# A change to a kernel

A Trainium2 kernel in Tile. Each change is traced through the code before it is run; then its result is given, and at the end why.

## The inputs

From the reference program:

~~~python
D_MODEL = 2048
BATCH = 1
SEQ = 256
DEPTH = 1
MIX_W = D_MODEL
DN_HEADS = 8
DN_HEAD_DIM = MIX_W // (2 * DN_HEADS)
DN_W = DN_HEADS * DN_HEAD_DIM
SB_HEADS = 8
SB_HEAD_DIM = MIX_W // (2 * SB_HEADS)
SB_W = SB_HEADS * SB_HEAD_DIM
CONV_K = 4
DN_CHUNK = 64
SB_BLOCK = 128
D_FF = ((8 * D_MODEL // 3 + 255) // 256) * 256
PLE_DIM = 256
RMS_EPS = 1e-6
L2_EPS = 1e-6
IN_SIZES = (DN_W, DN_W, DN_W, DN_W, DN_HEADS, DN_HEADS, SB_W, SB_W, SB_W)
IN_COLS = sum(IN_SIZES)
IN_SPLITS = tuple(int(s) for s in np.cumsum(IN_SIZES)[:-1])
kernel_name = "hybrid_deltanet_stickbreaking_macaron_block"
_drawn_inputs = setup_inputs
def setup_inputs(seed: int = 0) -> dict:
    key = jax.random.key(seed)
    ks = jax.random.split(key, 24)
    f32 = jnp.float32
    nrm = lambda k, shape, fan_in: jax.random.normal(k, shape, f32) * (fan_in ** -0.5)
    gain = lambda k, shape: 1.0 + 0.02 * jax.random.normal(k, shape, f32)
    dt = jnp.exp(jax.random.uniform(ks[20], (DEPTH, DN_HEADS), f32, np.log(1e-3), np.log(1e-1)))
    return {
        "x": jax.random.normal(ks[0], (BATCH, SEQ, D_MODEL), f32),
        "p": jax.random.normal(ks[1], (DEPTH, BATCH, SEQ, PLE_DIM), f32),
        "ffn1_norm": gain(ks[2], (DEPTH, D_MODEL)),
        "ffn1_w_gu": nrm(ks[3], (DEPTH, D_MODEL, 2 * D_FF), D_MODEL),
        "ffn1_w_down": nrm(ks[4], (DEPTH, D_FF, D_MODEL), D_FF),
        "mix_norm": gain(ks[5], (DEPTH, D_MODEL)),
        "w_in": nrm(ks[6], (DEPTH, D_MODEL, IN_COLS), D_MODEL),
        "dn_conv": nrm(ks[7], (DEPTH, CONV_K, 3 * DN_W), CONV_K),
        "dn_a_log": jnp.log(jax.random.uniform(ks[8], (DEPTH, DN_HEADS), f32, 1.0, 16.0)),
        "dn_dt_bias": dt + jnp.log(-jnp.expm1(-dt)),
        "dn_out_norm": gain(ks[9], (DEPTH, DN_HEAD_DIM)),
        "w_out": nrm(ks[10], (DEPTH, MIX_W, D_MODEL), MIX_W),
        "ffn2_norm": gain(ks[11], (DEPTH, D_MODEL)),
        "ffn2_w_gu": nrm(ks[12], (DEPTH, D_MODEL, 2 * D_FF), D_MODEL),
        "ffn2_w_down": nrm(ks[13], (DEPTH, D_FF, D_MODEL), D_FF),
        "ple_norm": gain(ks[14], (DEPTH, D_MODEL)),
        "ple_w_gate": nrm(ks[15], (DEPTH, D_MODEL, D_MODEL), D_MODEL),
        "ple_w_proj": nrm(ks[16], (DEPTH, PLE_DIM, D_MODEL), PLE_DIM),
        "final_norm": gain(ks[17], (D_MODEL,)),
    }
def setup_inputs(seed=0):
    import zlib
    import numpy as np
    out = dict(_drawn_inputs(seed))
    spreads = {}
    factors = {'ffn1_norm': 6.215,
     'mix_norm': 3.966,
     'dn_out_norm': 22.244,
     'ffn2_norm': 22.129,
     'ple_norm': 200.0,
     'final_norm': 22.538,
     'ple_w_gate': 30.872,
     'p': 8.0,
     'ple_w_proj': 8.0}
    for name, (base, spread) in spreads.items():
        noise = np.random.default_rng([zlib.crc32(name.encode()), seed]).standard_normal(out[name].shape)
        drawn = base * np.exp(spread * noise) if base else spread * noise
        out[name] = __import__('jax').numpy.asarray(drawn.astype(out[name].dtype))
    for name, factor in factors.items():
        out[name] = (out[name] * factor).astype(out[name].dtype)
    return out
~~~

## The kernel

This version passes the check below. Parts that the changes do not touch are left out, as marked.

~~~python
from contextlib import ExitStack
import numpy as np
import concourse.bass as bass
import concourse.tile as tile
from concourse import mybir
from concourse._compat import with_exitstack
from concourse.masks import make_identity
F32 = mybir.dt.float32
F32R = mybir.dt.float32r
AF = mybir.ActivationFunctionType
ALU = mybir.AluOpType
AX = mybir.AxisListType
P = 128
T = 256
D = 2048
DFF = 5632
NB = 512
KD = D // P
KF = DFF // P
H = 8
LEAD = 2
PARTS = ((0, 6), (6, 11))
NS = 2
W_IN_ORDER = (2, 0, 4, 3, 1, 5, 8, 10, 12, 9, 11, 13, 6, 7)
EPS = 1e-6
QSCALE = P ** -0.5
@with_exitstack
def block_kernel(ctx, tc, a, out):
    nc = tc.nc
    PSUM = bass.MemoryType.PSUM
    cp = ctx.enter_context(tc.tile_pool(name="cp", bufs=1))
    wp = ctx.enter_context(tc.tile_pool(name="wp", bufs=1))
    act = ctx.enter_context(tc.tile_pool(name="act", bufs=1))
    sm = ctx.enter_context(tc.tile_pool(name="sm", bufs=1))
    ps = ctx.enter_context(tc.tile_pool(name="ps", bufs=1, space=PSUM))
    def mm_ps(name):
        return ps.tile([P, NB], F32, tag="mm", name=name, bufs=4)
    def mx_ps(name):
        return ps.tile([P, NB], F32, tag="mx", name=name, bufs=4)
    lanes = Lanes(3)
    dr = ctx.enter_context(tc.tile_pool(name="dr", bufs=1, space=bass.MemoryType.DRAM))
    def weight_pair(src, pool=wp, bufs=3, parts=1):
        raw = wp.tile([P, 2, NB], F32, tag="raw", name="raw", bufs=4)
        hi = pool.tile([P, 2, NB], F32R, tag="whi", name="whi", bufs=bufs)
        lo = pool.tile([P, 2, NB], F32R, tag="wlo", name="wlo", bufs=bufs)
        for i in range(parts):
            j = slice(2 * i // parts, 2 * (i + 1) // parts)
            nc.sync.dma_start(out=raw[:, j, :], in_=src[:, j, :])
        for i in range(parts):
            j = slice(2 * i // parts, 2 * (i + 1) // parts)
            nc.scalar.copy(hi[:, j, :], raw[:, j, :])
            nc.vector.tensor_tensor(out=lo[:, j, :], in0=raw[:, j, :], in1=hi[:, j, :], op=ALU.subtract)
        return hi, lo
    order, split, done = [], [], [0, 0]
    def next_weights():
        ahead = min(LEAD, done[1] // 2)
        while done[0] < len(order):
            kind, src = order[done[0]]
            if kind != "load" and sum(k == kind for k, _ in split) > (ahead if kind == "pair" else 1):
                break
            done[0] += 1
            if kind == "load":
                src.load()
            elif kind == "sum":
                split.append((kind, next(src.sums)))
            else:
                split.append((kind, weight_pair(src, parts=2 if not done[1] and not split else 1)))
        done[1] += 1
        return split.pop(0)[1]
    def accumulate(outs, xs, nk):
        for g in range(nk // 2):
            whi, wlo = next_weights()
            for j in range(2):
                k = 2 * g + j
                xh, xl = xs(k)
                for t in range(2):
                    c = slice(t * P, (t + 1) * P)
                    st, sp = k == 0, k == nk - 1
                    nc.tensor.matmul(outs[t], xh[:, c], whi[:, j, :], start=st, stop=False)
                    nc.tensor.matmul(outs[t], xh[:, c], wlo[:, j, :], start=False, stop=False)
                    nc.tensor.matmul(outs[t], xl[:, c], whi[:, j, :], start=False, stop=sp)
            lanes.step()
    def products(ps_t, t, xs, ws, n):
        for g, (whi, wlo) in enumerate(ws):
            for j in range(2):
                k = 2 * g + j
                xh, xl = xs(k)
                c = slice(t * P, (t + 1) * P)
                nc.tensor.matmul(ps_t, xh[:, c], whi[:, j, n], start=k == 0, stop=False)
                nc.tensor.matmul(ps_t, xh[:, c], wlo[:, j, n], start=False, stop=False)
                nc.tensor.matmul(ps_t, xl[:, c], whi[:, j, n], start=False, stop=k == 2 * len(ws) - 1)
    zero = act.tile([P, NB], F32, tag="junk", name="zero", bufs=1)
    nc.vector.memset(zero[:, 0:P], 0.0)
    idle = mx_ps("idle")
    for _ in range(8):
        nc.tensor.matmul(idle[:, 0:P], zero[:, 0:P], zero[:, 0:P], start=True, stop=True)
    fill = sm.tile([P, 64], F32, tag="fill", name="fill")
    nc.gpsimd.memset(fill, 0.0)
    gains = cp.tile([P, 4, KD], F32, tag="gains", name="gains")
    nc.scalar.dma_start(out=gains, in_=a["gains"])
    h = act.tile([P, 2, D], F32, tag="h", name="h")
    ident = cp.tile([P, P], F32, tag="ident", name="ident")
    make_identity(nc, ident)
    mhalf = cp.tile([P, 2 * H], F32, tag="mhalf", name="mhalf")
    nc.vector.memset(mhalf, -0.5)
    warm = cp.tile([P, 16], F32, tag="warm", name="warm")
    nc.scalar.copy(warm, mhalf)
    def new_nT():
        hi = [act.tile([P, 4, T], F32R, tag="nTh", name="nTh", bufs=4) for _ in range(4)]
        lo = [act.tile([P, 4, T], F32R, tag="nTl", name="nTl", bufs=4) for _ in range(4)]
        return hi, lo
    def picker(hi, lo):
        return lambda k: (hi[k // 4][:, k % 4, :], lo[k // 4][:, k % 4, :])
    def split_scaled(hi, lo, src, gain):
        nc.scalar.activation(hi, src, AF.Copy, scale=gain)
        nc.vector.scalar_tensor_tensor(out=lo, in0=src, scalar=gain, in1=hi.bitcast(F32),
                                       op0=ALU.mult, op1=ALU.subtract)
    def transposed(src, dst):
        scr = dr.tile([P, 2, 4, P], F32, tag="scr", name="scr", bufs=2)
        tmp = [act.tile([P, 4, P], F32, tag="nat", name="tb", bufs=4) for _ in range(2)]
        for t in range(2):
            nc.vector.transpose(tmp[t].rearrange("p c (j x) -> p c j x", j=4),
                                src(t).rearrange("p (j c x) -> p c j x", j=4, c=4))
        yield
        for t in range(2):
# ... lines 126 to 131 left out
        yield
    def norm_block_behind(nT, which, j, tmp):
        hi, lo = nT
        yield
        tT = tmp()
        yield from transposed(lambda t: h[:, t, block(j)], tT)
        for kk in range(4):
            split_scaled(*(n[j][:, kk, :].rearrange("p (t q y) -> p (t q) y", t=2, q=4) for n in (hi, lo)),
                         tT[:, :, :, 32 * kk:32 * kk + 32].rearrange("p t q y -> p (t q) y"),
                         gains[:, which, 4 * j + kk:4 * j + kk + 1])
            if kk == 1:
                yield
    def norm_block(nT, which, j, tmp):
        if j < 3:
            lanes.add(0, norm_block_behind(nT, which, j, tmp))
            return
        hi, lo = nT
        for kk in range(2):
            tr = mx_ps("tr_n")
            for q in range(2):
                k = 4 * j + 2 * kk + q
                for t in range(2):
                    nc.tensor.transpose(tr[:, q * T + t * P:q * T + (t + 1) * P],
                                        h[:, t, k * P:(k + 1) * P], ident)
            for q in range(2):
                k = 4 * j + 2 * kk + q
                split_scaled(hi[j][:, 2 * kk + q, :], lo[j][:, 2 * kk + q, :],
                             tr[:, q * T:(q + 1) * T], gains[:, which, k:k + 1])
    def sumsq(stat, t, c, col):
        n = c.stop - c.start
        junk = act.tile([P, NB], F32, tag="junk", name="junk", bufs=1)
        nc.scalar.activation(junk[:, 0:n], h[:, t, c], AF.Square, accum_out=stat[:, t, col:col + 1])
    def block(j):
        return slice(j * NB, (j + 1) * NB)
    def new_stat():
        st = sm.tile([P, 2, 5], F32, tag="stat", name="stat", bufs=2)
        nc.vector.memset(st, 0.0)
        return st
    def rstd(stat, t=None):
        st, n = (stat, 2) if t is None else (stat[:, t:t + 1, :], 1)
        r = sm.tile([P, n], F32, tag="rstd", name="rstd", bufs=2)
        nc.vector.tensor_reduce(out=r, in_=st, axis=AX.X, op=ALU.add)
        nc.vector.tensor_scalar(out=r, in0=r, scalar1=1.0 / D, scalar2=EPS, op0=ALU.mult, op1=ALU.add)
        r2 = sm.tile([P, n], F32, tag="rstd2", name="rstd2", bufs=2)
        nc.gpsimd.tensor_tensor(out=r2, in0=r, in1=mhalf[:, 0:n], op=ALU.pow)
        return r2
    current = [None, None]
    class Group:
        def __init__(self, kind, part, src, ns, bank, nb=0):
            self.kind, self.part, self.src, self.ns, self.nb, self.bank = kind, part, src, ns, nb, bank
            self.last = part == len(PARTS) - 1
            self.banks = self.follower = None
            self.plain = [(b, g) for b in range(2) for g in range(ns, len(src[0]))]
            self.sums = self.all_sums()
        def new_banks(self):
            new = mx_ps if self.bank else mm_ps
            self.banks = [new(x) for x in (("d0", "d1") * 2 if self.kind == "dn" else ("g0", "g1", "u0", "u1"))]
        def load(self):
            fp = current[0]
            self.raw = [fp.tile([P, NS, 2, NB], F32, tag=f"R{b}", name=f"R{b}") for b in range(2)]
            for g in range(NS):
                for b in range(2):
                    nc.sync.dma_start(out=self.raw[b][:, g], in_=self.src[b][g])
        def all_sums(self):
            fp = current[0]
            def halved(w):
                hi = fp.tile([P, NS, NB], F32R, tag="shi", name="shi", bufs=2)
                lo = fp.tile([P, NS, NB], F32R, tag="slo", name="slo", bufs=2)
                nc.scalar.copy(hi, w)
                nc.vector.tensor_tensor(out=lo, in0=w, in1=hi, op=ALU.subtract)
                return hi, lo
            def add(out, x, y):
                nc.vector.tensor_tensor(out=out, in0=x, in1=y, op=ALU.add)
            (b11, b21), (b12, b22) = ([r[:, :, j, :] for j in range(2)] for r in self.raw)
            ws = halved(b11)
            add(b11, b11, b12)
            t2 = fp.tile([P, NS, NB], F32, tag="t2", name="t2")
            add(t2, b11, b22)
            yield ws
            yield halved(t2)
            ws = halved(b11)
            add(b12, b12, b22)
            yield ws
            yield halved(b12)
            ws = halved(b21)
            add(t2, t2, b21)
            yield ws
            yield halved(b22)
            yield halved(t2)
        def product(self, i, sides):
            if i == 0:
                self.new_banks()
            c11, c21, c12, c22 = self.banks
            out = (c11, c21, c12, c22, c11, c12, c21)[i]
            whi, wlo = next_weights()
            for g in range(NS):
                xh, xl = sides(i, g)
                st, sp = i < 4 and g == 0, i < 4 and g == NS - 1
                nc.tensor.matmul(out, xh, whi[:, g, :], start=st, stop=False, skip_group_check=True)
                nc.tensor.matmul(out, xh, wlo[:, g, :], start=False, stop=False, skip_group_check=True)
                nc.tensor.matmul(out, xl, whi[:, g, :], start=False, stop=sp, skip_group_check=True)
            def add(out, x, op):
                part = current[0].tile([P, NB], F32, tag="part", name="part", bufs=2)
                nc.scalar.copy(part, x)
                nc.vector.tensor_tensor(out=out, in0=out, in1=part, op=op)
            if i == 2:
                add(c21, c11, ALU.add)
            elif i == 3:
                add(c12, c21, ALU.subtract)
            elif i == 4:
                add(c21, c22, ALU.subtract)
                add(c22, c12, ALU.add)
    def plan(n):
        gu, down = a["w_gu" + n], a["w_down" + n]
        groups = []
        for p, (i0, i1) in enumerate(PARTS):
            for i in range(i0, i1):
                groups.append(Group("gu", p, [[gu[2 * i + b][g] for g in range(KD // 2)] for b in range(2)],
                                    NS if i else 0, len(groups) % 2))
            for nb in (0, 2):
                groups.append(Group("dn", p, [[down[nb + b][g] for g in range(2 * i0, 2 * i1)] for b in range(2)],
                                    0, len(groups) % 2, nb))
        made = []
        for i, group in enumerate(groups):
            group.follower = follower = groups[i + 1] if i + 1 < len(groups) else None
            first = 3 if i else 8
            at = []
            if follower is not None and follower.ns:
                free = len(group.plain) - 2 - first
                at = [first + min(j, j * free // 7) for j in range(7)]
            todo = []
            for j, (b, g) in enumerate(group.plain):
                if at and j == max(at[0] - 5, 0):
                    order.append(("load", follower))
                todo.append(("plain", (b, g)))
                order.append(("pair", group.src[b][g]))
                for x in range(7):
                    if at and at[x] == j:
                        todo.append(("seventh", x))
                        order.append(("sum", follower))
            made.append((group, todo))
        return made
    ffn_plan = {"1": plan("1")}
    order += [("pair", a["w_in"][blk][g]) for blk in W_IN_ORDER for g in range(KD // 2)]
    order += [("pair", a["w_out"][nb][g]) for nb in range(4) for g in range(KD // 2)]
    ffn_plan["2"] = plan("2")
    for nb in range(3):
        order += [("pair", a["w_pp"][nb])] + [("pair", a["w_pg"][nb][g]) for g in range(KD // 2)]
    order.append(("pair", a["w_pp"][3]))
    def halves(nT, late):
        fp = current[0]
        if late:
            for _ in range(3):
                yield
        hi, lo = nT[0][0], nT[1][0]
        x = fp.tile([P, 2, 4, P], F32, tag="tT", name="tT").rearrange("p t q y -> p (t q y)") \
            .rearrange("p (g j t y) -> p g j t y", g=NS, j=2, t=2)
        nc.vector.tensor_tensor(out=x.rearrange("p g j t y -> p (g j t y)"),
                                in0=hi.bitcast(F32).rearrange("p k x -> p (k x)"),
                                in1=lo.bitcast(F32).rearrange("p k x -> p (k x)"), op=ALU.add)
        a11, a12, a21, a22 = (x[:, :, j, t, :] for t in range(2) for j in range(2))
        s = fp.tile([P, 2, NB], F32, tag="sil", name="sil").rearrange("p t x -> p (t x)") \
            .rearrange("p (i g y) -> p i g y", i=4, g=NS)
        for o, y, z, op in ((0, a21, a22, ALU.subtract), (1, s[:, 0], a11, ALU.subtract),
                            (2, a21, a11, ALU.subtract), (3, s[:, 1], a12, ALU.add)):
            nc.vector.tensor_tensor(out=s[:, o], in0=y, in1=z, op=op)
        sh = fp.tile([P, 4, NS, P], F32R, tag="Sh", name="Sh")
        sl = fp.tile([P, 4, NS, P], F32R, tag="Sl", name="Sl")
        nc.scalar.copy(sh, s)
        nc.vector.tensor_tensor(out=sl, in0=s, in1=sh, op=ALU.subtract)
        def sides(i, g):
            if i in (0, 4, 6):
                k, t = 2 * g + (i > 0), i // 6
                return hi[:, k, t * P:(t + 1) * P], lo[:, k, t * P:(t + 1) * P]
            x = {1: 1, 2: 0, 3: 2, 5: 3}[i]
            return sh[:, x, g, :], sl[:, x, g, :]
        current[1] = sides
        yield
    def ffn(n, nT, r, scale, next_norm, stat):
        xs = picker(*nT)
        late = callable(r)
        with tc.tile_pool(name="ffn", bufs=1) as fp:
            hTh, hTl = [], []
            def down_input(u, sil, th, tl):
                for t in range(2):
                    nc.vector.scalar_tensor_tensor(out=sil[:, t, :], in0=u[t], scalar=r[:, t:t + 1], in1=sil[:, t, :],
                                                   op0=ALU.mult, op1=ALU.mult)
                yield
                tT = fp.tile([P, 2, 4, P], F32, tag="tT", name="tT")
                yield from transposed(lambda t: sil[:, t, :], tT)
                for t in range(2):
                    hi, lo = (x[:, :, t * P:(t + 1) * P].rearrange("p j (q y) -> p q j y", q=4) for x in (th, tl))
                    tv = tT[:, t].rearrange("p q (j y) -> p q j y", j=4)
                    nc.scalar.copy(hi, tv)
                    nc.vector.tensor_tensor(out=lo, in0=tv, in1=hi, op=ALU.subtract)
            def gated(g):
                sil = fp.tile([P, 2, NB], F32, tag="sil", name="sil")
                for t in range(2):
                    nc.scalar.activation(sil[:, t, :], g[t], AF.Silu, scale=r[:, t:t + 1])
                return sil
            nxt = None
            current[:] = [fp, None]
            lanes.add(1, halves(nT, late))
            for group, todo in ffn_plan[n]:
                dn = group.kind == "dn"
                if dn and group.last and nxt is None:
                    nxt = new_nT()
                if group.banks is None:
                    group.new_banks()
                for kind, one in todo:
                    if kind == "seventh":
                        group.follower.product(one, current[1])
                        continue
                    b, g = one
                    whi, wlo = next_weights()
                    for j in range(2):
                        k = 2 * g + j
                        xh, xl = picker(hTh, hTl)(2 * PARTS[group.part][0] * 2 + k) if dn else xs(k)
                        st, sp = not group.ns and k == 0, k == 2 * len(group.src[b]) - 1
                        for t in range(2):
                            c = slice(t * P, (t + 1) * P)
                            out = group.banks[2 * b + t]
                            nc.tensor.matmul(out, xh[:, c], whi[:, j, :], start=st, stop=False, skip_group_check=True)
                            nc.tensor.matmul(out, xh[:, c], wlo[:, j, :], start=False, stop=False, skip_group_check=True)
                            nc.tensor.matmul(out, xl[:, c], whi[:, j, :], start=False, stop=sp, skip_group_check=True)
                    lanes.step()
                    if g < len(group.src[b]) - 1:
                        continue
                    outs = group.banks[2 * b:2 * b + 2]
                    if dn:
                        nb = group.nb + b
                        for t in range(2):
                            hb = h[:, t, block(nb)]
                            nc.vector.scalar_tensor_tensor(out=hb, in0=outs[t], scalar=scale, in1=hb,
                                                           op0=ALU.mult, op1=ALU.add)
                            if group.last:
                                sumsq(stat, t, block(nb), nb)
                        if group.last:
                            norm_block(nxt, next_norm, nb, lambda: fp.tile([P, 2, 4, P], F32, tag="tT", name="tT"))
                    elif b == 0:
                        if not late:
                            sil = gated(outs)
                    else:
                        if late:
                            r = r()
                            sil = gated(group.banks[0:2])
                            late = False
                        th = fp.tile([P, 4, T], F32R, tag="hTh", name="hTh", bufs=PARTS[0][1])
                        tl = fp.tile([P, 4, T], F32R, tag="hTl", name="hTl", bufs=PARTS[0][1])
                        hTh.append(th)
                        hTl.append(tl)
                        gen = down_input(outs, sil, th, tl)
                        next(gen)
                        lanes.add(0, gen)
        return nxt
    nT = new_nT()
    def load_x(k0):
        xp = act.tile([P, 2, T], F32, tag="nat", name="xT", bufs=4)
        if k0 == 0:
            nc.sync.dma_start(out=xp[:, 0, :], in_=a["xT"][:, 0, :])
            nc.scalar.dma_start(out=xp[:, 1, :], in_=a["xT"][:, 1, :])
        else:
            nc.sync.dma_start(out=xp, in_=a["xT"][:, k0:k0 + 2, :])
        for k in (k0, k0 + 1):
            split_scaled(nT[0][k // 4][:, k % 4, :], nT[1][k // 4][:, k % 4, :], xp[:, k - k0, :],
                         gains[:, 0, k:k + 1])
    stat = new_stat()
# ... lines 399 to 413 left out
    load_x(0)
    lanes.add(0, first_loads())
    def r1():
        lanes.drain()
        return r_first[0]
    stat2 = new_stat()
    nT = ffn("1", nT, r1, 0.5, 1, stat2)
    stat = stat2
    r = rstd(stat)
    stat = new_stat()
    nT = mixer(tc, nc, a, act, mm_ps, mx_ps, accumulate, picker, new_nT, norm_block, sumsq, block, lanes,
               nT, r, h, stat, ident, mhalf)
    r = rstd(stat)
    stat = new_stat()
    pp = ctx.enter_context(tc.tile_pool(name="pp", bufs=1))
    pT = act.tile([P, 2, T], F32, tag="nat", name="pT", bufs=4)
    nc.sync.dma_start(out=pT, in_=a["pT"])
    ph = pp.tile([P, 2, T], F32R, tag="ph", name="ph")
    pl = pp.tile([P, 2, T], F32R, tag="pl", name="pl")
    nc.scalar.copy(ph, pT)
    nc.vector.tensor_tensor(out=pl, in0=pT, in1=ph, op=ALU.subtract)
    nT = ffn("2", nT, r, 0.5, 3, stat)
    r = rstd(stat)
    with tc.tile_pool(name="fin", bufs=1) as fp:
        fg = fp.tile([P, D], F32, tag="fg", name="fg")
        nc.scalar.dma_start(out=fg, in_=a["final_norm"].broadcast_to([P, D]))
        stat = new_stat()
        hf = fp.tile([P, 2, D], F32, tag="hf", name="hf")
        xs = picker(*nT)
        def gated(e, gt, c, t, col):
            n = c.stop - c.start
            s = act.tile([P, NB], F32, tag="nat", name="sg", bufs=4)[:, 0:n]
            nc.scalar.activation(s, gt, AF.Sigmoid, scale=r[:, t:t + 1])
            nc.vector.tensor_tensor(out=s, in0=e, in1=s, op=ALU.mult)
            nc.vector.tensor_tensor(out=h[:, t, c], in0=h[:, t, c], in1=s, op=ALU.add)
            sumsq(stat, t, c, col)
            nc.vector.tensor_tensor(out=hf[:, t, c], in0=h[:, t, c], in1=fg[:, c], op=ALU.mult)
        def embed(nb):
            e = [mx_ps("e") for _ in range(2)]
            accumulate(e, lambda k: (ph[:, k, :], pl[:, k, :]), 2)
            return e
        for nb in range(3):
            e = embed(nb)
            gt = [mm_ps("gt") for _ in range(2)]
            accumulate(gt, xs, KD)
            for t in range(2):
                gated(e[t], gt[t], block(nb), t, nb)
        e = embed(3)
        ws = [weight_pair(a["w_pg"][3][g], fp, KD // 2) for g in range(KD // 2)]
        for t in range(2):
            n = NB >> t
# ... lines 465 to 469 left out
            for j in range(4):
                c = slice(j * NB, (j + 1) * NB)
                if j % 2:
                    nc.scalar.activation(hf[:, t, c], hf[:, t, c], AF.Copy, scale=rt)
                else:
                    nc.vector.tensor_scalar(out=hf[:, t, c], in0=hf[:, t, c], scalar1=rt, scalar2=None, op0=ALU.mult)
                nc.sync.dma_start(out=out[t * P:(t + 1) * P, c], in_=hf[:, t, c])
class Lanes:
    def __init__(self, n):
        self.q = [[] for _ in range(n)]
    def add(self, lane, gen):
        self.q[lane].append(gen)
    def advance(self, lane):
        if self.q[lane]:
            try:
                next(self.q[lane][0])
            except StopIteration:
                self.q[lane].pop(0)
    def step(self):
        for lane in range(len(self.q)):
            self.advance(lane)
    def drain(self):
        while any(self.q):
            self.step()
def mixer(tc, nc, a, act, mm_ps, mx_ps, accumulate, picker, new_nT, norm_block, sumsq, block, lanes,
          nT, r, h, stat, ident, mhalf):
    xs = picker(*nT)
    C64 = P // 2
    CONV, CHAIN, STICK = 0, 1, 2
    blocks = list(W_IN_ORDER)
    with tc.tile_pool(name="mix", bufs=1) as mp, \
            tc.tile_pool(name="dram", bufs=1, space=bass.MemoryType.DRAM) as dp:
        one = mp.tile([P, 1], F32, tag="one", name="one")
        nc.gpsimd.memset(one, 1.0)
        tri = mp.tile([P, P], F32, tag="tri", name="tri")
        nc.gpsimd.memset(tri, 1.0)
# ... lines 506 to 508 left out
        conv = mp.tile([P, 3 * H, 4], F32, tag="conv", name="conv")
        nc.scalar.dma_start(out=conv, in_=a["conv"])
        onorm = mp.tile([P, P], F32, tag="onorm", name="onorm")
        nc.scalar.dma_start(out=onorm, in_=a["dn_out_norm"].broadcast_to([P, P]))
        alog = mp.tile([P, H], F32, tag="alog", name="alog")
        nc.scalar.dma_start(out=alog, in_=a["a_log"].broadcast_to([P, H]))
        dtb = mp.tile([P, H], F32, tag="dtb", name="dtb")
        nc.scalar.dma_start(out=dtb, in_=a["dt_bias"].broadcast_to([P, H]))
        Z = mp.tile([P, H, P], F32, tag="Z", name="Z")
        nc.gpsimd.memset(Z, 0.0)
        X = mp.tile([P, H, C64], F32, tag="X", name="X")
        nc.gpsimd.memset(X, 0.0)
        def natural(blk):
            assert blk == blocks.pop(0)
            o = [mm_ps("pj") for _ in range(2)]
            accumulate(o, xs, KD)
            return o
        def to_sbuf(o, dst=None):
            res = []
            for t in range(2):
                s = dst[t] if dst else act.tile([P, NB], F32, tag="nat", name="nat", bufs=4)
                nc.scalar.activation(s, o[t], AF.Copy, scale=r[:, t:t + 1])
                res.append(s)
            return res
        def transpose_pair(nat, pr):
            tr = mx_ps("tr_p")
            for q in range(2):
                for t in range(2):
                    nc.tensor.transpose(tr[:, q * T + t * P:q * T + (t + 1) * P],
                                        nat[t][:, (2 * pr + q) * P:(2 * pr + q + 1) * P], ident)
            return tr
        def transpose4(name, src):
            tr = mx_ps(name)
            for c in range(4):
                nc.tensor.transpose(tr[:, c * P:(c + 1) * P], src(c), ident)
            return tr
        def bc(x):
            return x.rearrange("p (c o) -> p c o", o=1).broadcast_to([P, 4, P])
        def v3(x):
            return x.rearrange("p (c e) -> p c e", c=4)
        def s2(name):
            return mp.tile([P, NB], F32, tag="s2", name=name, bufs=4)
        def w4(name, dt=F32):
            return mp.tile([P, 4 * T], dt, tag="w4", name=name, bufs=5)
        def small(name):
            return mp.tile([P, 2, H], F32, tag=name, name=name)
        xa, beta, nbeta, g, tmp = small("xa"), small("beta"), small("nbeta"), small("g"), small("tmp")
        sB, eG, eT = small("sB"), small("eG"), small("eT")
        cs = mp.tile([P, 3, 2, H], F32, tag="cs", name="cs")
        gc, g1, g2 = cs[:, 0], cs[:, 1], cs[:, 2]
        def decay_and_beta():
            wab = mp.tile([P, KD, 16], F32, tag="sol", name="wabr")
            nc.scalar.dma_start(out=wab, in_=a["w_ab"])
            wpad = mp.tile([P, 4, P], F32R, tag="s2", name="wpad", bufs=4)
            nc.vector.memset(wpad.bitcast(F32), 0.0)
            abT_ps = mx_ps("abT")
            for k in range(KD + 2):
                if k >= 2:
                    xh, xl = xs(k - 2)
                    w = wpad[:, (k - 2) % 4, :]
                    nc.tensor.matmul(abT_ps[:, 0:T], w, xh, start=k == 2, stop=False)
                    nc.tensor.matmul(abT_ps[:, 0:T], w, xl, start=False, stop=k == KD + 1)
                if k < KD:
                    w = wpad[:, k % 4, :]
# ... lines 573 to 583 left out
            ab = mp.tile([P, 2, 16], F32, tag="ab", name="ab")
            for t in range(2):
# ... lines 586 to 589 left out
                nc.scalar.activation(beta[:, t, :], ab[:, t, 8:16], AF.Sigmoid, scale=r[:, t:t + 1])
            nc.vector.tensor_scalar(out=nbeta, in0=beta, scalar1=-1.0, scalar2=None, op0=ALU.mult)
            yield
            nc.vector.scalar_tensor_tensor(out=tmp, in0=xa, scalar=-1.0, in1=xa, op0=ALU.mult, op1=ALU.max)
            nc.scalar.activation(tmp, tmp, AF.Exp, scale=-1.0)
            ea = mp.tile([P, H], F32, tag="ea", name="ea")
            nc.scalar.activation(ea, alog, AF.Exp)
            nc.scalar.activation(tmp, tmp, AF.Ln, bias=1.0)
            nc.vector.scalar_tensor_tensor(out=tmp, in0=xa, scalar=0.0, in1=tmp, op0=ALU.max, op1=ALU.add)
            for t in range(2):
                nc.vector.scalar_tensor_tensor(out=g[:, t, :], in0=tmp[:, t, :], scalar=-1.0, in1=ea,
# ... lines 601 to 605 left out
            nc.tensor.matmul(cs_ps[:, 0:16], tri, gflat, start=True, stop=True)
            nc.tensor.matmul(cs_ps[:, 16:32], one[0:C64].broadcast_to([C64, P]), gflat[0:C64], start=True, stop=True)
            cs2_ps = mx_ps("cs2")
            nc.tensor.matmul(cs2_ps[:, 0:16], one[C64:P].broadcast_to([C64, P]), gflat[C64:P], start=True, stop=True)
            csf = cs.rearrange("p c t h -> p (c t h)")
            nc.vector.tensor_copy(csf[:, 0:32], cs_ps[:, 0:32])
# ... lines 612 to 620 left out
        fill = mp.tile([P, 88], F32, tag="fill", name="fill")
        nc.gpsimd.memset(fill, 0.0)
        knq = [[mp.tile([P, 4, 2, P], F32, tag="kq", name="knq", bufs=4) for _ in range(2)] for _ in range(2)]
        kdec = [mp.tile([P, NB], F32, tag="kd", name="kdec", bufs=2) for _ in range(2)]
        vn_ = [w4("v").rearrange("p (t x) -> p t x", t=2) for _ in range(2)]
        rq = [mp.tile([P, 8], F32, tag="rq", name="rq", bufs=2) for _ in range(2)]
        ready = [0, 0]
        def rnorm(tr, ss, t):
            for c in range(4):
                junk = act.tile([P, NB], F32, tag="junk", name="junk", bufs=1)
                nc.scalar.activation(junk[:, 0:P], tr[:, c * P:(c + 1) * P], AF.Square,
                                     accum_out=ss[:, t * 4 + c:t * 4 + c + 1])
        def inv_sqrt(ss, dst):
            nc.vector.tensor_scalar(out=dst, in0=ss, scalar1=EPS, scalar2=None, op0=ALU.add)
            nc.gpsimd.tensor_tensor(out=dst, in0=dst, in1=mhalf[:, 0:8], op=ALU.pow)
        def conv_silu(nat, part, hg):
            y = mp.tile([P, 4 * T + P], F32, tag="cT", name="cT", bufs=3)[:, 0:4 * T]
            trp = [transpose_pair(nat, pr) for pr in range(2)]
            for pr in range(2):
                for q in range(2):
                    c = 2 * pr + q
                    x = trp[pr][:, q * T:(q + 1) * T]
                    yc = y[:, c * T:(c + 1) * T]
                    w = conv[:, part * H + hg * 4 + c, :]
                    nc.scalar.activation(yc, x, AF.Copy, scale=w[:, 3:4])
                    for s in (1, 2, 3):
                        nc.vector.scalar_tensor_tensor(out=yc[:, s:], in0=x[:, 0:T - s], scalar=w[:, 3 - s:4 - s],
                                                       in1=yc[:, s:], op0=ALU.mult, op1=ALU.add)
                    yield
            if part == 0:
                yv = y.rearrange("p (c t x) -> p c t x", c=4, t=2)
                for t in range(2):
                    nc.scalar.activation(knq[hg][t][:, :, 1, :], yv[:, :, t, :], AF.Silu)
                src = lambda c, t: knq[hg][t][:, c, 1, :]
            else:
                nc.scalar.activation(y, y, AF.Silu)
                src = lambda c, t: y[:, c * T + t * P:c * T + (t + 1) * P]
            yield
            trs = [transpose4("tr_b", lambda c: src(c, t)) for t in range(2)]
            if part == 2:
                for t in range(2):
                    nc.scalar.copy(vn_[hg][:, t], trs[t])
            else:
                ss = mp.tile([P, 8], F32, tag="ss", name="ss", bufs=2)
                for t in range(2):
                    rnorm(trs[t], ss, t)
                if part == 0:
                    inv_sqrt(ss, rq[hg])
                else:
                    inv_sqrt(ss, ss)
                    yield
# ... lines 672 to 678 left out
                    for t in range(2):
                        tr = transpose4("tr_kn", lambda c: kns[t][:, c * P:(c + 1) * P])
                        nc.scalar.copy(knq[hg][t][:, :, 0, :], v3(tr))
            ready[hg] += 1
            yield
        def dn_block(part, hg):
            nat = to_sbuf(natural(2 * part + hg))
            lanes.add(CONV, conv_silu(nat, part, hg))
        o_nat = [mp.tile([P, 2, NB], F32, tag="onat", name="onat", bufs=2) for _ in range(2)]
        begun = [False, False]
        def chain(hg):
# ... lines 690 to 692 left out
            for t in range(2):
                gb = transpose4("gb", lambda c: gc[:, t, hg * 4 + c:hg * 4 + c + 1].broadcast_to([P, P]))
                for b, s in ((0, gc), (C64, sB)):
                    nc.vector.tensor_tensor(out=dec[:, t, :, b:b + C64], in0=v3(gb)[:, :, b:b + C64],
# ... lines 697 to 705 left out
            AT = w4("AT").rearrange("p (t c i) -> p t c i", t=2, c=4)
# ... lines 707 to 720 left out
            N = dec.rearrange("p t c i -> p (t c) i")
            sc = dp.tile([H, 4, 32, 32], F32, tag="sc", name="sc", bufs=2)
# ... lines 723 to 726 left out
            L = mp.tile([P, 4 * T], F32, tag="lt", name="L")
            nc.sync.dma_start(out=L, in_=sc.rearrange("x b j i -> (x b) (j i)")
                              .rearrange("q (o n) -> q o n", o=1).broadcast_to([32, 4, 1024]))
            sol = mp.tile([P, 8, 32], F32, tag="sol", name="sol")
# ... lines 731 to 735 left out
            for i in range(1, 32):
                pm = mp.tile([P, 8, 32], F32, tag="pm", name="pm")
                nc.vector.tensor_tensor(out=pm[:, :, 0:i + 1], in0=sol[:, :, 0:i + 1],
                                        in1=Lv[:, i:i + 1, 0:i + 1].broadcast_to([P, 8, i + 1]), op=ALU.mult)
                nc.vector.tensor_reduce(out=sol[:, :, i:i + 1], in_=pm[:, :, 0:i + 1], axis=AX.X, op=ALU.add)
                if i % 4 == 3 or i % 2 and lanes.q[CONV]:
                    yield
            sc2 = dp.tile([H, 4, 32, 32], F32, tag="sc2", name="sc2", bufs=2)
# ... lines 744 to 783 left out
            def each(pst, lhs, rhs):
                for c in range(4):
                    cc = slice(c * P, (c + 1) * P)
                    nc.tensor.matmul(pst[:, cc], lhs(c), rhs[:, cc], start=True, stop=True)
            up = mx_ps("up")
            each(up, lambda c: Z[:, c, :], v[:, 0])
            u = s2("u")
            nc.vector.tensor_tensor(out=v3(u), in0=v3(up), in1=bc(beta[:, 0, hs]), op=ALU.mult)
# ... lines 792 to 794 left out
            S = s2("S")
# ... lines 796 to 802 left out
            R = s2("R")
# ... lines 804 to 817 left out
            coef = mp.tile([P, 8], F32, tag="coef", name="coef", bufs=2)
# ... lines 819 to 835 left out
        sb_ready = [0, 0]
        def sb_pair(nat, dst, hg):
            for pr in range(2):
                tr = transpose_pair(nat, pr)
                if pr:
                    nc.vector.tensor_copy(dst[:, pr * NB:(pr + 1) * NB], tr)
                else:
                    nc.scalar.copy(dst[:, pr * NB:(pr + 1) * NB], tr)
            sb_ready[hg] += 1
            yield
        def sb_block(part, hg):
            full = mp.tile([P, 4 * T], F32, tag="sb", name="sb", bufs=6)
            o = natural(8 + 2 * part + hg)
            (sq, sk, sv)[part].append(full)
            if part < 2:
                lanes.add(CONV, sb_pair(to_sbuf(o), full, hg))
            else:
                to_sbuf(o, [full[:, t * NB:(t + 1) * NB] for t in range(2)])
                sb_ready[hg] += 1
        sbT = ([], [])
        def stick_a(hd):
# ... lines 857 to 862 left out
            st = mp.tile([P, 3, P + T], F32, tag="cT", name="st", bufs=3)
# ... lines 864 to 877 left out
        def stick_b(st):
            at = mx_ps("at")
            for b in range(3):
                nc.tensor.transpose(at[:, b * P:(b + 1) * P], st[:, 0, b * P:(b + 1) * P], ident)
            nc.scalar.copy(st[:, 1], at[:, 0:P + T])
        def stick_c(hd, st):
            hg, c = hd // 4, hd % 4
            aT = st[:, 1]
            o = mx_ps("so")
            nc.tensor.matmul(o[:, 0:T], sv[hg][:, c * P:(c + 1) * P], aT[:, 0:T], start=True, stop=False)
            nc.tensor.matmul(o[:, P:T], sv[hg][:, NB + c * P:NB + (c + 1) * P], aT[:, T:T + P], start=False, stop=True)
            hi, lo = sbT[0][hg][:, c, :], sbT[1][hg][:, c, :]
            nc.scalar.copy(hi, o[:, 0:T])
            nc.vector.tensor_tensor(out=lo, in0=o[:, 0:T], in1=hi, op=ALU.subtract)
        def stick():
            while not begun[1]:
                yield
            for part in range(2):
                sbT[part].append(mp.tile([P, 4, T], F32R, tag="kq", name="sbT", bufs=4))
# ... lines 897 to 910 left out
        def gate(y, hg):
# ... lines 912 to 916 left out
            else:
                th, tl = (mp.tile([P, 4, T], F32R, tag="kq", name="dnT", bufs=4) for _ in range(2))
# ... lines 919 to 935 left out
        for hg in range(2):
            zp = natural(6 + hg)
            y = [act.tile([P, NB], F32, tag="nat", name="zg", bufs=4) for _ in range(2)]
# ... lines 939 to 943 left out
        def pick(k):
            oT, hg = ((dnT, 0), (sbT, 0), (sbT, 1), (dnT, 1))[k // 4]
            while len(oT[0]) <= hg:
                lanes.step()
            if k >= 4 and not ready_all:
                lanes.drain()
                ready_all.append(True)
            return oT[0][hg][:, k % 4, :], oT[1][hg][:, k % 4, :]
        for nb in range(4):
# ... lines 953 to 958 left out
            norm_block(nxt, 2, nb, lambda: mp.tile([P, 4 * T + P], F32, tag="cT", name="tT", bufs=3)[:, 0:4 * T]
                       .rearrange("p (t q x) -> p t q x", t=2, q=4))
    return nxt
def _blocks(w, cols=NB):
    k, n = w.shape
    return np.ascontiguousarray(w.reshape(k // 256, 2, P, n // cols, cols).transpose(3, 0, 2, 1, 4))
# ... lines 965 to 973 left out
        gu = f[f"ffn{n}_w_gu"][0]
        b = _blocks(gu)
        nb = DFF // NB
# ... lines 977 to 993 left out
def kernel(**inputs):
# ... lines 995 to 998 left out
    for name, v in _layout(inputs).items():
        arrays[f"in_{name}"] = v
        aps[name] = nc.dram_tensor(f"in_{name}", v.shape, mybir.dt.from_np(v.dtype), kind="ExternalInput").ap()
    out = nc.dram_tensor("out_dram", (T, D), F32, kind="ExternalOutput").ap()
# ... lines 1003 to 1007 left out
~~~

## The check

Each version is built for the chip and then run in the instruction-level simulator with its race detector on. The run must end, and the outputs must be finite and agree with the reference within bounds. A version can fail by a data race, a semaphore race, a deadlock, NaN or inf, wrong values, a read of memory that it has not written, or a refusal by the build. The simulator fills memory that was never written with NaN and refuses most reads of bytes that still belong to an earlier tile. Tile gives a tile its slot at its first write; tiles of one tag take their slots in the order in which the code first writes them, while other ready work may be reordered; a deadlock over slots is found when the kernel is built.

## Change 1, to the kernel above

~~~diff
--- before.py
+++ after.py
@@ -19,7 +19,7 @@
 KF = DFF // P
 H = 8
 LEAD = 2
-PARTS = ((0, 6), (6, 11))
+PARTS = ((0, 3), (3, 7), (7, 11))
 NS = 2
 W_IN_ORDER = (2, 0, 4, 3, 1, 5, 8, 10, 12, 9, 11, 13, 6, 7)
 EPS = 1e-6
@@ -175,7 +175,7 @@
         r2 = sm.tile([P, n], F32, tag="rstd2", name="rstd2", bufs=2)
         nc.gpsimd.tensor_tensor(out=r2, in0=r, in1=mhalf[:, 0:n], op=ALU.pow)
         return r2
-    current = [None, None]
+    current, sides = [None], {}
     class Group:
         def __init__(self, kind, part, src, ns, bank, nb=0):
             self.kind, self.part, self.src, self.ns, self.nb, self.bank = kind, part, src, ns, nb, bank
@@ -218,20 +218,20 @@
             yield ws
             yield halved(b22)
             yield halved(t2)
-        def product(self, i, sides):
+        def product(self, i):
             if i == 0:
                 self.new_banks()
             c11, c21, c12, c22 = self.banks
             out = (c11, c21, c12, c22, c11, c12, c21)[i]
             whi, wlo = next_weights()
             for g in range(NS):
-                xh, xl = sides(i, g)
+                xh, xl = sides[self.kind](i, g)
                 st, sp = i < 4 and g == 0, i < 4 and g == NS - 1
                 nc.tensor.matmul(out, xh, whi[:, g, :], start=st, stop=False, skip_group_check=True)
                 nc.tensor.matmul(out, xh, wlo[:, g, :], start=False, stop=False, skip_group_check=True)
                 nc.tensor.matmul(out, xl, whi[:, g, :], start=False, stop=sp, skip_group_check=True)
             def add(out, x, op):
-                part = current[0].tile([P, NB], F32, tag="part", name="part", bufs=2)
+                part = act.tile([P, NB], F32, tag="nat", name="part", bufs=4)
                 nc.scalar.copy(part, x)
                 nc.vector.tensor_tensor(out=out, in0=out, in1=part, op=op)
             if i == 2:
@@ -247,10 +247,10 @@
         for p, (i0, i1) in enumerate(PARTS):
             for i in range(i0, i1):
                 groups.append(Group("gu", p, [[gu[2 * i + b][g] for g in range(KD // 2)] for b in range(2)],
-                                    NS if i else 0, len(groups) % 2))
+                                    NS if i > (n == "1") else 0, len(groups) % 2))
             for nb in (0, 2):
                 groups.append(Group("dn", p, [[down[nb + b][g] for g in range(2 * i0, 2 * i1)] for b in range(2)],
-                                    0, len(groups) % 2, nb))
+                                    NS, len(groups) % 2, nb))
         made = []
         for i, group in enumerate(groups):
             group.follower = follower = groups[i + 1] if i + 1 < len(groups) else None
@@ -278,34 +278,30 @@
     for nb in range(3):
         order += [("pair", a["w_pp"][nb])] + [("pair", a["w_pg"][nb][g]) for g in range(KD // 2)]
     order.append(("pair", a["w_pp"][3]))
-    def halves(nT, late):
+    def halves(kind, hi, lo, wait=0):
+        for _ in range(wait):
+            yield
         fp = current[0]
-        if late:
-            for _ in range(3):
-                yield
-        hi, lo = nT[0][0], nT[1][0]
-        x = fp.tile([P, 2, 4, P], F32, tag="tT", name="tT").rearrange("p t q y -> p (t q y)") \
-            .rearrange("p (g j t y) -> p g j t y", g=NS, j=2, t=2)
-        nc.vector.tensor_tensor(out=x.rearrange("p g j t y -> p (g j t y)"),
-                                in0=hi.bitcast(F32).rearrange("p k x -> p (k x)"),
+        x = fp.tile([P, 2, 4, P], F32, tag="tT", name="tT").rearrange("p t q y -> p (t q y)")
+        nc.vector.tensor_tensor(out=x, in0=hi.bitcast(F32).rearrange("p k x -> p (k x)"),
                                 in1=lo.bitcast(F32).rearrange("p k x -> p (k x)"), op=ALU.add)
+        x = x.rearrange("p (g j t y) -> p g j t y", g=NS, j=2, t=2)
         a11, a12, a21, a22 = (x[:, :, j, t, :] for t in range(2) for j in range(2))
-        s = fp.tile([P, 2, NB], F32, tag="sil", name="sil").rearrange("p t x -> p (t x)") \
-            .rearrange("p (i g y) -> p i g y", i=4, g=NS)
+        s = fp.tile([P, 4, NS, P], F32, tag="S", name="S")
         for o, y, z, op in ((0, a21, a22, ALU.subtract), (1, s[:, 0], a11, ALU.subtract),
                             (2, a21, a11, ALU.subtract), (3, s[:, 1], a12, ALU.add)):
             nc.vector.tensor_tensor(out=s[:, o], in0=y, in1=z, op=op)
-        sh = fp.tile([P, 4, NS, P], F32R, tag="Sh", name="Sh")
-        sl = fp.tile([P, 4, NS, P], F32R, tag="Sl", name="Sl")
+        sh = fp.tile([P, 4, NS, P], F32R, tag="Sh" + kind, name="Sh")
+        sl = fp.tile([P, 4, NS, P], F32R, tag="Sl" + kind, name="Sl")
         nc.scalar.copy(sh, s)
         nc.vector.tensor_tensor(out=sl, in0=s, in1=sh, op=ALU.subtract)
-        def sides(i, g):
+        def side(i, g):
             if i in (0, 4, 6):
                 k, t = 2 * g + (i > 0), i // 6
                 return hi[:, k, t * P:(t + 1) * P], lo[:, k, t * P:(t + 1) * P]
             x = {1: 1, 2: 0, 3: 2, 5: 3}[i]
             return sh[:, x, g, :], sl[:, x, g, :]
-        current[1] = sides
+        sides[kind] = side
         yield
     def ffn(n, nT, r, scale, next_norm, stat):
         xs = picker(*nT)
@@ -330,8 +326,8 @@
                     nc.scalar.activation(sil[:, t, :], g[t], AF.Silu, scale=r[:, t:t + 1])
                 return sil
             nxt = None
-            current[:] = [fp, None]
-            lanes.add(1, halves(nT, late))
+            current[0] = fp
+            lanes.add(1, halves("gu", nT[0][0], nT[1][0], 3 if late else 0))
             for group, todo in ffn_plan[n]:
                 dn = group.kind == "dn"
                 if dn and group.last and nxt is None:
@@ -340,7 +336,7 @@
                     group.new_banks()
                 for kind, one in todo:
                     if kind == "seventh":
-                        group.follower.product(one, current[1])
+                        group.follower.product(one)
                         continue
                     b, g = one
                     whi, wlo = next_weights()
@@ -368,6 +364,7 @@
                                 sumsq(stat, t, block(nb), nb)
                         if group.last:
                             norm_block(nxt, next_norm, nb, lambda: fp.tile([P, 2, 4, P], F32, tag="tT", name="tT"))
+                            lanes.advance(0)
                     elif b == 0:
                         if not late:
                             sil = gated(outs)
@@ -376,13 +373,15 @@
                             r = r()
                             sil = gated(group.banks[0:2])
                             late = False
-                        th = fp.tile([P, 4, T], F32R, tag="hTh", name="hTh", bufs=PARTS[0][1])
-                        tl = fp.tile([P, 4, T], F32R, tag="hTl", name="hTl", bufs=PARTS[0][1])
+                        th = fp.tile([P, 4, T], F32R, tag="hTh", name="hTh", bufs=max(i1 - i0 for i0, i1 in PARTS))
+                        tl = fp.tile([P, 4, T], F32R, tag="hTl", name="hTl", bufs=max(i1 - i0 for i0, i1 in PARTS))
                         hTh.append(th)
                         hTl.append(tl)
                         gen = down_input(outs, sil, th, tl)
                         next(gen)
                         lanes.add(0, gen)
+                        if len(hTh) - 1 == PARTS[group.part][0]:
+                            lanes.add(0, halves("dn", th, tl))
         return nxt
     nT = new_nT()
     def load_x(k0):
~~~

### Trace

1. The diff, hunk by hunk.
- `PARTS` becomes 3, 4 and 4 blocks, so there are 5+6+6 = 17 groups per FFN.
- `current` shrinks to the pool; `sides` becomes a dict keyed "gu"/"dn".
- `product` looks up `sides[self.kind]`. Its `part` tile moves from `ffn` tag `part` (2 bufs) to `act` tag `nat` (4 bufs).
- `plan`: "gu" gets `NS` when `i > (n == "1")`; "dn" gets `NS` instead of 0.
- `halves` takes a kind, tiles and wait; new tags `S`, `Shgu`, `Slgu`, `Shdn`, `Sldn`.
- `ffn` adds `halves("gu", ...)` on lane 1.
- `lanes.advance(0)` follows `norm_block` in the last dn groups.
- `hTh`/`hTl` go from 6 bufs to 4, and `halves("dn", th, tl)` joins lane 0 after each part's first tile.

2. Space. An `hTh` tile is 4·256·4 = 4 KiB, so 12 tiles become 8, freeing 16 KiB. `part` frees 4 KiB. `S` adds 4 KiB, `Shdn` and `Sldn` add 4 KiB each. The net is 8 KiB less, so space closes.

3. Slot reuse in `hTh`. Tiles 0,1,2 | 3,4,5,6 | 7..10 land in slots 0,1,2 | 3,0,1,2 | 3,0,1,2. Tile 4 reuses tile 0's slot. All reads of tile 0, including the Strassen reads of the second dn group (emitted inside the first), are emitted before block 4's `down_input`. Closed by the order of `groups`.

4. Order against todo. For part 0's first dn group, `plain` holds b in 0..1 and g in 2..5, 8 entries. `free` = 8−2−3 = 3, so `at` = 3,3,3,4,4,5,5, and the follower's load sits at j = 0. Pairs and sums are appended to `order` and `todo` in the same sequence, so `split.pop(0)` returns the right kind. `R0`/`R1` reload only after all seven sums of the previous user have been traced. A third `shi` tile needs the first sum's products, which are emitted before the next `next_weights` call. No cycle shows here.

5. PSUM. Groups alternate `mm` and `mx` with 4 banks each. Index 16, the last, is even and so uses `mm`, as index 14 did in the old plan of 15. The block-3 `tr_n` tiles use `mx`, whose group 15 banks have been evacuated by then. With `ns` = 2, `st` is false and the plain products add onto banks started by products 0..3. The indices match: `banks[2*b+t]` is c11, c21, c12, c22. Closed.

6. Are the "dn" sides set in time? In part 0, `halves("dn")` is queued behind tile 0's generator; both finish within the steps of block 1's group (at least 12 plain pairs). The products for the first dn group start in block 2's group, at j = 3. `sides["dn"]` exists by then, and for later parts it is replaced only after the earlier part's products. Closed.

7. `part` in `nat`. It may share the tag with the two `tb` tiles held over a yield of `transposed`. Between two steps at most three parts arise (one from product 3, two from product 4), each copied and read at once. Two slots remain beside the `tb` pair, and a later part can take one freed by an earlier part. No held cycle appears from the printed lines.

8. Now the new, shorter dn walk: is every `hTh` tile written before its products are traced? The last gu block of a part reaches its epilogue after `lanes.step()`, and there does `next(gen)`; `lanes.add(0, gen)`. That first `next` stops at the `yield` after the `scalar_tensor_tensor` lines. The `th`/`tl` tiles are still unwritten. Further resumptions are needed:
- resume 1: allocates `tT`, enters `transposed`, does the vector transposes, stops at its first `yield`;
- resume 2: runs the loop partly left out (126 to 131), stops no later than the printed final `yield`;
- resume 3 at the earliest: `nc.scalar.copy(hi, tv)` and the subtract write `th` and `tl`.
The left-out lines can only add yields to the two printed ones.

9. Run part 0 by hand. After block 2's epilogue, dn group 0 starts; its `plain` starts at (0, 2), because `ns` = 2.
- j = 0, g = 2: k = 4,5, `picker` index 0+k, tile 1. Matmuls, then step 1 (resume 1).
- j = 1, g = 3: k = 6,7, tile 1. Step 2 (resume 2).
- j = 2, g = 4: k = 8,9, `hi[8 // 4]` = `hTh[2]`. The matmuls `xh[:, c]` are traced now, with only two resumptions done.
- Step 3 follows these matmuls, and only then, at the earliest, are the writes to `hTh[2]`, `hTl[2]` traced.

10. Does anything else advance lane 0 in between? `product` does not step lanes, and its first call here comes at j = 3. `next_weights` does not either. The new `lanes.advance(0)` is under `if group.last`, false for part 0, and it comes after `norm_block`. `r1`'s drain ran in block 0. Lane 0 can only be more loaded than assumed, which would delay the writes further. Nothing closes the question.

11. Other parts, for contrast. Parts 1 and 2 have 8 pairs; tile 3 of the part is first read at g = 6, j = 4, after four steps, so three resumptions fit if no hidden yields exist. In the old plan the last tile was read at g = 10 or g = 8 with `ns` = 0, after at least eight steps. Part 0's three blocks with two pairs removed break the distance even if no hidden yields exist. Both FFNs use the same `PARTS`, so it occurs in each, already in the first.

12. Consequence. Tile takes dependencies from access history in trace order. The read of tile 2 precedes any traced write of that tile, so no read-after-write edge can make the matmul wait. Slot 2 of `hTh` is untouched in FFN 1 until then: the bytes are unwritten, or belong to an earlier pool's tile. The later write is ordered after the read, the wrong way round. Since a slot is given at first write, the build could instead stop over a read of a tile without a slot; that is the competing form.

13. Weighing. Space, PSUM banks, weight order and Strassen sides close. The read of `hTh[2]` and `hTl[2]` at g = 4 of part 0's first dn group is certain, being fixed by trace order rather than scheduling. The forecast is a failure as a read of memory not yet written, with a stop over the missing slot as the lesser possibility.

Verdict before the run: it reads memory that it has not written, or goes out of bounds (chance of passing: 5 in 100).

### Result

The version read memory that it had not written, or went out of bounds.

~~~text
RuntimeError: Attempt to read data for sbuf tensor hTh_1276 (id: 244) accessed memory that's uninitialized
~~~

## Trying a fix

Step 9 of the trace found it: `hTh_1276` (id 244) carries the `hTh` name of the tile `xh` reads at g = 4 before its write is traced. The repair must finish lane 0 before the last tile's first read, whatever number of yields `transposed` holds.

~~~diff
--- before.py
+++ after.py
@@ -340,4 +340,6 @@
                         continue
                     b, g = one
+                    while dn and group.nb + b == 0 and g >= len(group.src[b]) - 2 and lanes.q[0]:
+                        lanes.advance(0)
                     whi, wlo = next_weights()
                     for j in range(2):
~~~

In part 0, g = 4 now finishes block 2's `down_input`, so `hTh[2]` and `hTl[2]` are written before the matmuls; `hTl` is covered too. Parts 1 and 2 get the same guard at g = 6. The drained work uses no PSUM and adds no tile, so the space total stays. The remaining risk is a second fault that the early stop hid, such as a cycle over `nat` slots or an error bound missed by the wider use of sums. Chance of passing: 84 in 100.

The patched version passed the check.

The run confirms that finishing lane 0 before g = 4 removes the uninitialised read and exposes no second fault; the patched version was not run on a chip. The patch cures the fault by placing the writes first. That the drained work uses no PSUM rests in part on lines 126 to 131 of `transposed`, which are left out. It gives up interleaving the rest of `down_input` with the last tile's pairs. In parts 1 and 2 it acts only if work remains in lane 0, and no run tested it there alone.

## Why change 1 failed

Tile takes dependencies from the access history in traced order, so nothing makes a read wait for a write traced later; the message agrees with this but does not state the rule. Before the change, the "dn" groups had `ns` = 0 and parts of 6 and 5 blocks, so at least eight steps preceded the first read of a part's last tile. After it, two steps precede that read in part 0, while the write needs at least three resumptions.

The result on a chip would be harmed too: the code itself makes the matmul use whatever bytes that slot held.

The trace in hindsight. The forecast was right. Steps 8 and 9 decided it and hold. Step 8 used the left-out lines of `transposed` only as a lower bound on yields, and step 11 left hidden yields open. The result settles step 12's doubt: the build did not stop over a missing slot, and the bytes were reported as uninitialised. The patched version passed with the writes traced first, which agrees with the same explanation.

To carry over. When a change shortens a loop whose steps advance a generator that writes a tile, count the resumptions the generator needs before its write against those made before the tile's first traced read, in the shortest trip.
